# A change to a kernel

A Trainium2 kernel in Tile. Each change is traced through the code before it is run; then its result is given, and at the end why.

## The inputs

From the reference program:

~~~python
D_MODEL = 1024
BATCH = 1
SEQ = 512
DEPTH = 2
GRID_W = 64
CTX_LEN = 256
HEAD_DIM = 64
NA_HEADS = 8
NA_WIDTH = NA_HEADS * HEAD_DIM
WIN_R = 8
WIN_C = 16
GQA_Q_HEADS = 8
GQA_KV_HEADS = 2
GQA_GROUP = GQA_Q_HEADS // GQA_KV_HEADS
GQA_WIDTH = GQA_Q_HEADS * HEAD_DIM
GQA_KV_WIDTH = GQA_KV_HEADS * HEAD_DIM
Q_BLOCK = 128
ROPE_THETA = 10000.0
ROT_AXIS = HEAD_DIM // 2
EPS = 1e-6
SPLIT_SIZES = (NA_WIDTH, NA_WIDTH, GQA_KV_WIDTH, GQA_KV_WIDTH,
               NA_WIDTH, GQA_WIDTH, NA_WIDTH, GQA_WIDTH, D_MODEL, D_MODEL)
KV_COLS = 2 * NA_WIDTH + 2 * GQA_KV_WIDTH
IN_COLS = sum(SPLIT_SIZES)
kernel_name = "hybrid_na_gqa_prefix_dit"
_drawn_inputs = setup_inputs
def setup_inputs(seed: int = 0) -> dict:
    key = jax.random.key(seed)
    ks = jax.random.split(key, 16)
    f32 = jnp.float32
    nrm = lambda k, shape, s: jax.random.normal(k, shape, f32) * s
    return {
        "x": nrm(ks[0], (BATCH, SEQ, D_MODEL), 1.0),
        "c": nrm(ks[1], (BATCH, D_MODEL), 1.0),
        "ctx": nrm(ks[2], (BATCH, CTX_LEN, D_MODEL), 1.0),
        "c_ctx": nrm(ks[3], (D_MODEL,), 1.0),
        "w_ada": nrm(ks[4], (DEPTH, D_MODEL, 3 * D_MODEL), D_MODEL ** -0.5),
        "b_ada": nrm(ks[5], (DEPTH, 3 * D_MODEL), 0.02),
        "norm_g": 1.0 + nrm(ks[6], (DEPTH, D_MODEL), 0.05),
        "w_in": nrm(ks[7], (DEPTH, D_MODEL, IN_COLS), D_MODEL ** -0.5),
        "q_norm_a": 1.0 + nrm(ks[8], (DEPTH, HEAD_DIM), 0.05),
        "k_norm_a": 1.0 + nrm(ks[9], (DEPTH, HEAD_DIM), 0.05),
        "q_norm_b": 1.0 + nrm(ks[10], (DEPTH, HEAD_DIM), 0.05),
        "k_norm_b": 1.0 + nrm(ks[11], (DEPTH, HEAD_DIM), 0.05),
        "rpb": nrm(ks[12], (DEPTH, NA_HEADS, 2 * WIN_R - 1, 2 * WIN_C - 1), 0.1),
        "w_o_a": nrm(ks[13], (DEPTH, NA_WIDTH, D_MODEL), NA_WIDTH ** -0.5),
        "w_o_b": nrm(ks[14], (DEPTH, GQA_WIDTH, D_MODEL), GQA_WIDTH ** -0.5),
        "w_out": nrm(ks[15], (DEPTH, D_MODEL, D_MODEL), D_MODEL ** -0.5),
    }
def setup_inputs(seed=0):
    import zlib
    import numpy as np
    out = dict(_drawn_inputs(seed))
    spreads = {}
    factors = {'b_ada': 3.645,
     'norm_g': 3.98,
     'q_norm_a': 8.0,
     'k_norm_a': 8.0,
     'q_norm_b': 8.0,
     'k_norm_b': 8.0,
     'rpb': 8.0}
    for name, (base, spread) in spreads.items():
        noise = np.random.default_rng([zlib.crc32(name.encode()), seed]).standard_normal(out[name].shape)
        drawn = base * np.exp(spread * noise) if base else spread * noise
        out[name] = __import__('jax').numpy.asarray(drawn.astype(out[name].dtype))
    for name, factor in factors.items():
        out[name] = (out[name] * factor).astype(out[name].dtype)
    return out
~~~

## The kernel

This version passes the check below. Parts that the changes do not touch are left out, as marked.

~~~python
from contextlib import ExitStack
import concourse.bass as bass
import concourse.tile as tile
from concourse import mybir
from concourse._compat import with_exitstack
F32 = mybir.dt.float32
F32R = mybir.dt.float32r
BF16 = mybir.dt.bfloat16
AF = mybir.ActivationFunctionType
ALU = mybir.AluOpType
AX = mybir.AxisListType.X
DM = 1024
NLAT = 512
NCTX = 256
NTOK = NLAT + NCTX
HD = 64
GRID_W = 64
ROWS = 8
KT = DM // 128
EPS = 1e-6
NEG = -1.0e30
NP_NA = (7, 8)
STAGE_T = (1, 2)
NP_GQ = (10, 11)
NT_NA, NT_GQ = 2, 2
NA_POOL = (1, 3)
GQ_POOL = (1, 3)
GATES = (3, 3)
PRE_NA, PRE_GQ = 1, 2
ON_PE, ON_DVE = mybir.EngineType.PE, mybir.EngineType.DVE
ON_ACT, ON_POOL, ON_SP = mybir.EngineType.Activation, mybir.EngineType.Pool, mybir.EngineType.SP
AT = (2, 3)
PARTS = ((0, 1), (1, 2), (2, 3), (3, 5), (5, 7), (7, 8))
PART_AT = (0, 0, 1, 2, 3, 5)
TURN = (0, 2)
AKG, YB = ((0, 1, 2), (3, 4, 5)), 5
WT = (0, 1)
XB, RX = 6, 2
C_AK, C_AV, C_BKV, C_AQ, C_BQ, C_AZ, C_BZ, C_GA, C_GB = (
    0, 512, 1024, 1280, 1792, 2304, 2816, 3328, 4352)
def R(ap):
    return ap.bitcast(F32R)
def F(ap):
    return ap.bitcast(F32)
@with_exitstack
def hybrid_kernel(es: ExitStack, tc, x, ctx, cvec, w_ada, w_ada0, small, gvec, w_in, w_o_a, w_o_b, w_out,
                  bias_int, bias_edge, rope, ident_d, out):
    nc = tc.nc
    V, S, G, T = nc.vector, nc.scalar, nc.gpsimd, nc.tensor
    cp = es.enter_context(tc.tile_pool(name="cp", bufs=1))
    bigp = es.enter_context(tc.tile_pool(name="bigp", bufs=9))
    wp = es.enter_context(tc.tile_pool(name="wp", bufs=8))
    sp = es.enter_context(tc.tile_pool(name="sp", bufs=3))
    ztp = es.enter_context(tc.tile_pool(name="ztp", bufs=2))
    drp = es.enter_context(tc.tile_pool(name="drp", bufs=1, space=bass.MemoryType.DRAM))
    uid = [0]
    def nm(s):
        uid[0] += 1
        return f"{s}_{uid[0]}"
    def big(name):
        return bigp.tile([128, 3072], F32, tag="big", name=nm(name))
    pm = {}
    def ps_pool(stack, kind, bufs, cols):
        pool = tc.tile_pool(name=nm("ps" + kind), bufs=bufs, space=bass.MemoryType.PSUM, reuse_waits="tile")
        pm[kind] = (stack.enter_context(pool), cols)
# ... lines 66 to 68 left out
    def open_ps(x=0, **kinds):
        if "es" in pm:
            pm["es"].close()
        pm["es"] = ExitStack()
        pm["n"], pm["i"] = x + 1, 0
        if x:
            kinds["x"] = (x, 512)
        for kind, (bufs, cols) in kinds.items():
            ps_pool(pm["es"], kind, bufs, cols)
    def psw(n=512, kind="w"):
        if kind == "w":
            kind = "f" if pm["i"] % pm["n"] == 0 else "x"
            pm["i"] += 1
        pool, cols = pm[kind]
        return pool.tile([128, cols], F32, tag=kind, name=nm("ps" + kind))[:, :n]
    x0, ctx0 = x[0], ctx[0]
    o_lat = out[0].rearrange("(r c) d -> c r d", c=GRID_W)
    xs1 = drp.tile([NLAT, DM], F32, name="xs1")
    zs = drp.tile([128, 4, NTOK], F32, name="zs")
    gd = [drp.tile([16, 128], F32, name=f"gd{i}") for i in range(2)]
    cd = drp.tile([16, 128], F32, name="cd")
    gs = [drp.tile([128, 4, NTOK], F32, name=f"gs{c}") for c in range(4)]
    def x_src(t):
        if t < 4:
            return x0[128 * t:128 * t + 128, :]
        return ctx0[(t - 4) * 128:(t - 3) * 128, :]
    es_n = ExitStack()
    open_ps(x=5)
    ident = cp.tile([128, 128], F32, name="ident")
    st_es = ExitStack()
    stp = st_es.enter_context(tc.tile_pool(name="stp", bufs=1))
    crow = stp.tile([16, 128], F32, name="crow")
    stg = stp.tile([68, 128], F32, name="stg")
# ... lines 102 to 104 left out
    npool = es_n.enter_context(tc.tile_pool(name="nrm", bufs=2, reuse_waits="tile"))
    def load_x(t):
        xe = npool.tile([128, DM + 1], F32, tag="x", name=nm("x"), bufs=XB)
        G.memset(xe[:, DM:DM + 1], (DM * EPS) ** 0.5)
        xe0.append(xe)
        xts0.append(xe[:, 0:DM])
        nc.sync.dma_start(xts0[t], x_src(t))
# ... lines 112 to 117 left out
    def ada_load(k):
        w = (npool.tile([128, 2048], F32, tag="rawx", name=nm("rawx"), bufs=RX) if k % 2 == 0
             else big("rawy")[:, 0:2048])
        nc.sync.dma_start(w, w_ada0[k])
        ada_w[k] = w
    def raw_tile():
        return wp.tile([128, 512], F32, tag="raw", name=nm("raw"), bufs=3)
    def load_raw(k):
        raw0.append(raw_tile())
        nc.sync.dma_start(raw0[k], w_in[0][128 * k:128 * k + 128, C_AK:C_AK + 512])
# ... lines 128 to 134 left out
    ehalf = cp.tile([128, 32], F32, name="ehalf")
    G.memset(ehalf, -0.5)
    cth = stp.tile([16, 128], F32, name="cth")
    csl = stp.tile([16, 128], F32, name="csl")
    asum = cp.tile([128, 24, 2, 2], F32, name="asum")
    scol = stp.tile([128, 8, 32], F32, name="scol")
    gcol = cp.tile([128, 68], F32, name="gcol")
    bsc = cp.tile([128, 2, 8], F32, name="bsc")
    g32 = cp.tile([128, 2, 8], F32, name="g32")
    zero = stp.tile([128, 256], F32, name="zero")
# ... lines 145 to 147 left out
    def wake(n, cols):
        pt = psw(512, "t")
        for i in range(n):
            T.matmul(pt[:, :cols], zero[:, 0:128], zero[:, :cols], start=True, stop=True)
    def tanh():
        S.activation(cth, crow, AF.Tanh, scale=0.5)
    def silu():
        V.scalar_tensor_tensor(csl, cth, 1.0, crow, ALU.add, ALU.mult)
        V.tensor_scalar(csl, csl, 0.5, None, ALU.mult)
    def silu_b():
        pt = psw(16, "t")
        T.transpose(pt, csl, ident[0:16, 0:16])
        V.tensor_copy(scol[:, :, 0:2], pt.rearrange("p (v k) -> p k v", v=2))
    def constants():
        pt = psw(68, "t")
        T.transpose(pt, stg, ident[0:68, 0:68])
        V.tensor_copy(gcol, pt)
        V.tensor_scalar(bsc, gcol[:, 0:32].rearrange("p (l a k) -> p l a k", l=2, a=2)[:, :, 1, :], 1.0, None, ALU.add)
        V.tensor_scalar(g32, gcol[:, 32:48].rearrange("p (l k) -> p l k", l=2), 32.0, None, ALU.mult)
    modc = cp.tile([128, 2, 2, 16], F32, name="modc")
    def mod_finish(l, sums, k0, k1):
        n = k1 - k0
        sh, sc = modc[:, l, :, k0:k1], modc[:, l, :, 8 + k0:8 + k1]
        row = lambda a: a.unsqueeze(1).to_broadcast([128, 2, n])
        V.tensor_tensor(sh, sums[:, 0].rearrange("p k v -> p v k"), row(gcol[:, 16 * l + k0:16 * l + k1]), ALU.add)
        if n == 1:
            V.scalar_tensor_tensor(sc, sums[:, 1].rearrange("p k v -> p v k"), bsc[:, l, k0:k1],
                                   row(g32[:, l, k0:k1]), ALU.add, ALU.mult)
        else:
            V.tensor_tensor(sc, sums[:, 1].rearrange("p k v -> p v k"), row(bsc[:, l, k0:k1]), ALU.add)
            V.tensor_tensor(sc, sc, row(g32[:, l, k0:k1]), ALU.mult)
    ada_row = []
    def ada_part(q):
# ... lines 181 to 183 left out
        ws = [(ada_w[k].rearrange("p (i n) -> p i n", n=256 * m), i) for k in range(k0, k1) for i in range(8 // m)]
# ... lines 185 to 187 left out
        def rest():
            row = npool.tile([128, 512], F32, tag="row", name=nm("row"), bufs=1)
            S.copy(row[:, :256 * m], pt)
            ada_row.append(row)
        return rest
    def ada_turn(q):
# ... lines 194 to 199 left out
        def rest():
            sums = npool.tile([128, 2, 2, 2], F32, tag="sums", name=nm("sums"))
            V.tensor_reduce(sums.rearrange("p a f v -> p (a f) v") if m == 2 else sums[:, :, 0],
                            pt.rearrange("p (f j v) -> p f v j", f=2 * m, j=4)[:, :, 0:2, :], AX, ALU.add)
            mod_finish(0, sums[:, :, 0:m], k0, k1)
        return rest
    def ada_steps(l, tiles, halves, nv, pool):
        cb = {}
        def load(h):
            cb[h] = pool.tile([128, 2, 512], F32, tag="cb", name=nm("cb"), bufs=1)
            for v in range(nv):
                src = cd[8 * v + 4 * h:8 * v + 4 * h + 4].rearrange("k p -> (k p)").unsqueeze(0)
                nc.sync.dma_start(cb[h][:, v, :], src.to_broadcast([128, 512]))
        def load_tile(h, i):
            cb["w"] = pool.tile([128, 512], F32, tag="rawb", name=nm("rawb"), bufs=2)
            nc.sync.dma_start(cb["w"], w_ada[l, h, i])
        def dot(h, i, v):
            if v == 0:
                load_tile(h, i)
            w = cb["w"]
            o = w if v == nv - 1 else pool.tile([128, 512], BF16, tag="junk", name=nm("junk"), bufs=1)
            behind(ON_DVE, lambda: V.tensor_tensor_reduce(o, w, cb[h][:, v, :], 1.0, 0.0, ALU.mult, ALU.add,
                                                          asum[:, i, h, v:v + 1]))
# ... lines 223 to 226 left out
    def ada_sum(a, b, nv):
        s = sp.tile([128, b - a, 2], F32, tag="as", name=nm("as"), bufs=1)
        V.tensor_tensor(s[:, :, 0:nv], asum[:, a:b, 0, 0:nv], asum[:, a:b, 1, 0:nv], ALU.add)
        return s
    def ada_mod(l):
        mod_finish(l, ada_sum(0, 16, 2).rearrange("p (a k) v -> p a k v", a=2), 0, 8)
    def ada_gate(l, nv):
        g = sp.tile([128, 2, 8], F32, tag="ag", name=nm("ag"), bufs=1)
        n = 8 * nv
        V.tensor_tensor(g[:, 0:nv], ada_sum(16, 24, nv)[:, :, 0:nv].rearrange("p k v -> p v k"),
                        gcol[:, 52 + 8 * l:60 + 8 * l].unsqueeze(1).to_broadcast([128, nv, 8]), ALU.add)
        V.tensor_scalar(g[:, 0:nv], g[:, 0:nv], 0.5, None, ALU.mult)
        nc.sync.dma_start(gd[l][0:n].rearrange("n p -> p n"), g[:, 0:nv].rearrange("p v k -> p (v k)"))
    def make_hx(l, t, xt, hx, pool):
        full = pool.tile([128, 8, 128], F32, tag="full", name=nm("full"), bufs=2)
        ss = sp.tile([128, 1], F32, tag="ss1", name=nm("ss1"))
        S.activation(full.rearrange("p a b -> p (a b)"), xt, AF.Square, accum_out=ss)
        G.tensor_scalar(ss, ss, DM * EPS, None, ALU.add)
        G.tensor_tensor(ss, ss, ehalf[:, 0:1], ALU.pow)
        y = pool.tile([128, DM], F32, tag="y", name=nm("y"), bufs=1)
        V.tensor_scalar(y, xt, ss, None, ALU.mult)
        v = 0 if t < 4 else 1
        full = pool.tile([128, 8, 128], F32, tag="full", name=nm("full"), bufs=2)
        for h in range(2):
            pt = psw(512, "t")
            for k in range(4):
                T.transpose(pt[:, 128 * k:128 * k + 128], y[:, 512 * h + 128 * k:512 * h + 128 * k + 128], ident)
            for k in range(4):
                kk = 4 * h + k
                S.activation(full[:, kk, :], pt[:, 128 * k:128 * k + 128], AF.Identity,
                             bias=modc[:, l, v, kk:kk + 1], scale=modc[:, l, v, 8 + kk:9 + kk])
            hi = hx[0][h].rearrange("p (k n) -> p k n", k=4)[:, :, 128 * t:128 * t + 128]
            lo = hx[1][h].rearrange("p (k n) -> p k n", k=4)[:, :, 128 * t:128 * t + 128]
            V.tensor_copy(R(hi), full[:, 4 * h:4 * h + 4, :])
            V.tensor_tensor(R(lo), full[:, 4 * h:4 * h + 4, :], hi, ALU.subtract)
    def start_ss(t):
        junk = npool.tile([128, DM + 1], F32, tag="junk", name=nm("junk"), bufs=1)
        ss = npool.tile([128, 1], F32, tag="ss0", name=nm("ss0"), bufs=XB)
        S.activation(junk, xe0[t], AF.Square, accum_out=ss)
        def scale(h):
            V.tensor_scalar(xts0[t][:, 512 * h:512 * h + 512], xts0[t][:, 512 * h:512 * h + 512], ss, None, ALU.mult)
        def rest():
            G.tensor_tensor(ss, ss, ehalf[:, 0:1], ALU.pow)
            scale(0)
            return lambda: scale(1)
        return rest
    def start_turn(t, h):
        pt = psw(512, "t")
        for k in range(4):
            T.transpose(pt[:, 128 * k:128 * k + 128], xts0[t][:, 512 * h + 128 * k:512 * h + 128 * k + 128], ident)
        return lambda copy: copy(yT[h].rearrange("p (k n) -> p k n", k=4)[:, :, 128 * t:128 * t + 128],
                                 pt.rearrange("p (k n) -> p k n", k=4))
    def start_mod(k, n0, n1, eng=None):
        d = yT[k // 4].rearrange("p (k n) -> p k n", k=4)[:, k % 4, :]
        hi, lo = hx_k(hx0, 0, k), hx_k(hx0, 1, k)
        for v, (c0, c1) in enumerate(((n0, min(n1, 512)), (max(n0, 512), n1))):
            if c0 < c1:
                V.tensor_scalar(d[:, c0:c1], d[:, c0:c1], modc[:, 0, v, 8 + k:9 + k], modc[:, 0, v, k:k + 1],
                                ALU.mult, ALU.add)
        S.copy(R(hi[:, n0:n1]), d[:, n0:n1])
        return lambda e: e.tensor_tensor(R(lo[:, n0:n1]), d[:, n0:n1], hi[:, n0:n1], ALU.subtract)
    def split_hi(raw):
        hi = wp.tile([128, 512], F32R, tag="whi", name=nm("whi"), bufs=8)
        S.copy(hi, raw)
        return hi
    def split_lo(raw, hi, eng):
        lo = wp.tile([128, 512], F32R, tag="wlo", name=nm("wlo"), bufs=8)
        eng.tensor_tensor(lo, raw, F(hi), ALU.subtract)
        return hi, lo
    def load_w(src, col0, n, nk, lo_eng, k0=0, own=None, bufs=8):
        pool, x = (wp, "") if own is None else (own, "x")
        res = []
        for k in range(k0, k0 + nk):
            raw = raw_tile()
            nc.sync.dma_start(raw[:, :n], src[128 * k:128 * k + 128, col0:col0 + n])
            hi = pool.tile([128, 512], F32R, tag="whi" + x, name=nm("whi"), bufs=bufs)
            S.copy(hi[:, :n], raw[:, :n])
            lo = pool.tile([128, 512], F32R, tag="wlo" + x, name=nm("wlo"), bufs=bufs)
# ... lines 305 to 308 left out
    def load_w2(src, col0, nk, lo_eng):
        res = []
        for i in range(nk // 2):
            raw = raw_tile()
            nc.sync.dma_start(raw.rearrange("p (k n) -> p k n", k=2),
                              src[256 * i:256 * i + 256, col0:col0 + 256].rearrange("(k p) n -> p k n", k=2))
            hi = wp.tile([128, 512], F32R, tag="whi", name=nm("whi"), bufs=8)
            S.copy(hi, raw)
            lo = wp.tile([128, 512], F32R, tag="wlo", name=nm("wlo"), bufs=8)
            lo_eng(i).tensor_tensor(lo, raw, F(hi), ALU.subtract)
            res += [(hi[:, c:c + 256], lo[:, c:c + 256]) for c in (0, 256)]
        return res
    pool_lo = lambda k: G
    bq_lo = lambda k: G if k % 4 == 0 else V
    mix_lo = lambda k: V if k % 2 == 1 else G
    def hx_k(hx, part, k):
        return hx[part][k // 4].rearrange("p (k n) -> p k n", k=4)[:, k % 4, :]
    def mm3(ps, lhs, rhs, first, last):
        T.matmul(ps, lhs[0], rhs[0], start=first, stop=False)
        T.matmul(ps, lhs[0], rhs[1], start=False, stop=False)
        T.matmul(ps, lhs[1], rhs[0], start=False, stop=last)
    def tok_mm(ps, w, n, a, t, k0, k1):
        for k in range(k0, k1):
            hi, lo = a(0, k), a(1, k)
            mm3(ps, (R(hi[:, 128 * t:128 * t + 128]), R(lo[:, 128 * t:128 * t + 128])),
                (w[k][0][:, :n], w[k][1][:, :n]), k == 0, k == KT - 1)
    def tok_proj(w, n, a, t, evac):
        ps = psw(n)
        tok_mm(ps, w, n, a, t, 0, KT)
        evac(t, ps)
        turn_late(hp["lag"])
    def chan_proj(w, f, a, n0, n1, evac):
        ps = psw(n1 - n0)
        nk = len(w)
        for k in range(nk):
            hi, lo = a(0, k), a(1, k)
            mm3(ps, (w[k][0][:, 128 * f:128 * f + 128], w[k][1][:, 128 * f:128 * f + 128]),
                (R(hi[:, n0:n1]), R(lo[:, n0:n1])), k == 0, k == nk - 1)
        evac(f, n0, n1, ps)
    hp = {"late": [], "lag": 0}
    def behind(engine, fn):
        ins = nc.cur_bb.bb.instructions
        n = len(ins)
        last = next((i.name for i in ins[::-1] if i.engine == engine), None)
        fn()
        for i in nc.cur_bb.bb.instructions[n:]:
            if i.engine == engine:
                if last is not None:
                    tc.add_manual_dep(i, last, mybir.DependencyInfo(
                        mybir.DependencyClass.NoSync, mybir.DependencyReason.DATA), reason="program order")
                last = i.name
    def turn_late(n):
        while len(hp["late"]) > n:
            behind(ON_PE, hp["late"].pop(0))
    def run(fill, n):
        for _ in range(min(n, len(fill))):
            fill.pop(0)()
    def open_heads(stack, name, bufs):
        hp["p"] = stack.enter_context(tc.tile_pool(name=name, bufs=bufs, reuse_waits="tile"))
        hp["sq"] = [hp["p"].tile([128, 8, HD + 1], F32, name=nm("sq"), bufs=1) for _ in range(2)]
        for sq in hp["sq"]:
            V.memset(sq[:, :, HD:HD + 1], HD * EPS)
    def head_ss(ps, nh, ss):
        sq = hp["sq"][0]
        hp["sq"].reverse()
        S.activation(sq[:, :nh, 0:HD], ps.rearrange("p (h d) -> p h d", d=HD), AF.Square)
        V.tensor_reduce(ss, sq[:, :nh], AX, ALU.add)
    def head_pow(ss, n):
        G.tensor_tensor(ss, ss, ehalf[:, :n], ALU.pow)
    def head_rstd(ps, nh):
        ss = sp.tile([128, 8], F32, tag="ss8", name=nm("ss8"))
        head_ss(ps, nh, ss[:, :nh])
        head_pow(ss[:, :nh], nh)
        return ss[:, :nh]
    def mul_heads(dst, ps, rs, nh):
        V.tensor_tensor(dst.rearrange("p (h d) -> p h d", d=64),
                        ps.rearrange("p (h d) -> p h d", d=64),
                        rs.unsqueeze(2).to_broadcast([128, nh, 64]), ALU.mult)
    def to_channels(*a):
        hp["late"].append(lambda: turn(*a))
    def turn(y, npair, dst, t, perm, g):
        n = 128 * npair
        pt = psw(n, "t")
# ... lines 392 to 408 left out
    def evac_na(dst, perm, g, bufs=2, copy=None):
        def f(t, ps):
            y = hp["p"].tile([128, 512], F32, tag="y", name=nm("y"), bufs=bufs)
            if copy is not None:
                copy(t)(y, ps)
                ps = y
            rs = head_rstd(ps, 8)
            mul_heads(y, ps, rs, 8)
            to_channels(y, 4, dst, t, perm, g)
        return f
    def split_v(ps, hi, lo, hi_src=None):
        S.copy(R(hi), ps)
        V.tensor_tensor(R(lo), ps, hi, ALU.subtract)
    def evac_va(dsts):
        def f(t, ps):
            d = dsts[t // 3].rearrange("p (t n) -> p t n", t=3)[:, t % 3, :]
            d = d.rearrange("p (r q d) -> p r q d", q=4, d=64)
            s = ps.rearrange("p (r e d) -> p r e d", e=2, d=64)
            hi, lo = d[:, :, 0:4:3, :], d[:, :, 1:3, :]
            split_v(s, hi, lo)
        return f
    def rope_heads(npair, ps, rs, ta, tb, dst, t):
        nh, n = 2 * npair, 128 * npair
        y = hp["p"].tile([128, 512], F32, tag="ry", name=nm("ry"), bufs=2)
        mul_heads(y[:, :n], ps, rs, nh)
        r = hp["p"].tile([128, n], F32, tag=f"rr{npair}", name=nm("rr"), bufs=4 if npair == 1 else 3)
# ... lines 435 to 443 left out
    def layer(l, hx, nxt, start):
        first = l == 0
# ... lines 446 to 449 left out
        W = w_in[l]
        nv = 2 if first else 1
        def gate_steps(halves, pool):
            return (ada_steps(l, range(16, 24), halves, nv, pool)
                    + ([lambda: ada_gate(l, nv)] if 1 in halves else []))
        gq = gcol[:, 48 + 2 * l:49 + 2 * l]
        gk = cp.tile([128, 1], F32, name=nm("gk"))
        def scale_gk():
            V.tensor_scalar(gk, gcol[:, 49 + 2 * l:50 + 2 * l], 8.0, None, ALU.mult)
        if not first:
            scale_gk()
        att = {}
        def fill_chunks(col0, dst, spill, silu, eng):
            def evac(f, n0, n1, ps):
                if spill is None:
                    d = dst().rearrange("p (f n) -> p f n", f=4)[:, f, n0:n1]
                else:
                    d = ztp.tile([128, 512], F32, tag="zt", name=nm("zt"))[:, :n1 - n0]
                S.activation(d, ps, AF.Tanh, scale=0.5)
                if silu:
                    V.scalar_tensor_tensor(d, d, 1.0, ps, ALU.add, ALU.mult)
                if spill is not None:
                    nc.sync.dma_start(spill[:, f, n0:n1], d)
            res = []
            for i in range(2):
                st = {}
                def ld(i=i, st=st):
                    st["w"] = load_w2(W, col0 + 256 * i, KT, eng)
                res.append((ld, [lambda f=f, n0=n0, n1=n1, i=i, st=st:
                                 chan_proj(st["w"], f, a_hx, n0, n1, lambda f, a, b, ps: evac(2 * i + f, a, b, ps))
                                 for f in range(2) for n0, n1 in spans]))
            return res
        def in_order(chunks):
            res = [ld for ld, _ in chunks[:2]]
            for i, (_, pieces) in enumerate(chunks):
                res += pieces
                if i + 2 < len(chunks):
                    res.append(chunks[i + 2][0])
            return res
        tg = [None] * 4
        n_na = GATES[l]
        def g_chunks(c):
            col0 = (C_GA, C_GB, C_GA + 512, C_GB + 512)[c]
            return fill_chunks(col0, None, gs[c], False, mix_lo)
        gated = {}
        def hilo_tiles(name):
            return [big(name + part).rearrange("p (f n) -> p f n", f=4) for part in "hl"]
        def hilo(src, dst, fs, lo_eng=G):
            sv = src.rearrange("p (f n) -> p f n", f=4)
            for f in fs:
                S.copy(R(dst[0][:, f, :ntok]), sv[:, f, :ntok])
                lo_eng.tensor_tensor(R(dst[1][:, f, :ntok]), sv[:, f, :ntok], dst[0][:, f, :ntok], ALU.subtract)
        def load_tg(c):
            nc.sync.dma_start(tg[c].rearrange("p (f n) -> p f n", f=4)[:, :, :ntok], gs[c][:, :, :ntok])
        def o_chunks(br, prepare, evac):
            src = (w_o_a if br == "a" else w_o_b)[l]
            act = lambda part, k: gated[br][part][:, k, :]
            res = []
            for i in range(4):
                st = {}
                def ld(i=i, st=st):
                    st["w"] = load_w2(src, 256 * i, 4, mix_lo)
                pieces = [lambda f=f, n0=n0, n1=n1, i=i, st=st:
                          chan_proj(st["w"], f, act, n0, n1, lambda f, a, b, ps: evac(2 * i + f, a, b, ps))
                          for f in range(2) for n0, n1 in spans]
                res.append((ld, ([prepare] if i == 0 and prepare else []) + pieces))
            return res
        def prepare():
            gated["a"] = hilo_tiles("ga")
            hilo(za, gated["a"], range(4))
            for c in (0, 2):
                tg[c] = big("tg")
                load_tg(c)
        def tg_part(c, f, n0, n1):
            return tg[2 * (f // 4) + c].rearrange("p (f n) -> p f n", f=4)[:, f % 4, n0:n1]
        def evac_a(f, n0, n1, ps):
            a = tg_part(0, f, n0, n1)
            V.scalar_tensor_tensor(a, a, 1.0, ps, ALU.add, ALU.mult)
        bgp_es = ExitStack()
        kav = big("ka").rearrange("p (j n) -> p j n", j=4)
        if first:
# ... lines 531 to 536 left out
            def evac_ak(ts):
                n = 8 * len(ts)
                ss = sp.tile([128, 32], F32, tag="ss32", name=nm("ss32"), bufs=1)
                for i, t in enumerate(ts):
                    y = hp["p"].tile([128, 512], F32, tag="y", name=nm("y"), bufs=YB)
                    (V.tensor_copy if t % 2 else S.copy)(y, pss[t])
                    head_ss(y, 8, ss[:, 8 * i:8 * i + 8])
                    ys.append(y)
                head_pow(ss[:, :n], n)
                for i, t in enumerate(ts):
                    mul_heads(ys[t], ys[t], ss[:, 8 * i:8 * i + 8], 8)
                    to_channels(ys[t], 4, kav, t, False, gk)
            evac_ak(AKG[0])
            hp["lag"] = 4
            bg = ada_steps(1, range(16), (0,), 2, hp["p"])
        else:
            open_heads(bgp_es, f"cp{l}", 1)
            w = load_w(W, C_AK, 512, KT, mix_lo)
            hp["lag"] = 2
            for t in range(6):
                tok_proj(w, 512, a_hx, t, evac_na(kav, False, gk, 4))
            bg = gate_steps((0, 1), hp["p"])
            run(bg, 1)
        per_bg = -(-len(bg) // (3 + qt))
        va = [big("va0"), big("va1")]
        w = load_w(W, C_AV, 512, KT, mix_lo)
        for t in range(6):
            tok_proj(w, 512, a_hx, t, evac_va(va))
            if first:
                if t == 0:
                    for ts in AKG[1:]:
# ... lines 568 to 571 left out
        qav = big("qa").rearrange("p (j n) -> p j n", j=4)
        w = load_w(W, C_AQ, 512, KT, mix_lo, own=hp["p"])
        za = big("za")
        fill = fill_chunks(C_AZ, lambda: za, None, True, mix_lo) + fill_chunks(C_BZ, None, zs, True, mix_lo)
        gates = []
        for c in range(4):
# ... lines 578 to 580 left out
        for t in range(qt):
            tok_proj(w, 512, a_hx, t, evac_na(qav, True, gq, YB if first else 4))
            run(bg, per_bg)
        run(bg, len(bg))
# ... lines 585 to 589 left out
        if True:
            def softmax_tail(p, n, r, pieces, eng=None):
                V.reciprocal(r, r)
                for i, (c0, c1) in enumerate(pieces):
                    if eng is None:
                        V.tensor_scalar(p[:, c0:c1], p[:, c0:c1], r[:, i:i + 1], 0.5, ALU.mult, ALU.mult)
                    else:
                        G.tensor_scalar(r[:, i:i + 1], r[:, i:i + 1], 0.5, None, ALU.mult)
                        G.tensor_tensor(p[:, c0:c1], p[:, c0:c1],
                                        r[:, i:i + 1].to_broadcast([128, c1 - c0]), ALU.mult)
            def transpose_split(blocks, n0=0, n1=512):
                att["turn"] += 1
                pt = psw(512, "s" if att["spare"] and att["turn"] % 2 else "t")
                for src, c0 in blocks:
                    if c0 is None:
                        T.transpose(pt.rearrange("p (s n) -> p s n", n=64)[:, 0:8:7, :], src, ident)
                    else:
                        T.transpose(pt[:, c0:c0 + 128], src, ident)
                if att["spare"]:
                    hi, lo = R(p_tile()[:, 0:512]), R(p_tile()[:, 0:512])
                else:
                    hi = att["p"].tile([128, 512], F32R, tag="pth", name=nm("pth"), bufs=att["nt"])
                    lo = att["p"].tile([128, 512], F32R, tag="ptl", name=nm("ptl"), bufs=att["nt"])
                S.copy(hi[:, n0:n1], pt[:, n0:n1])
                V.tensor_tensor(lo[:, n0:n1], pt[:, n0:n1], F(hi[:, n0:n1]), ALU.subtract)
                return hi, lo
            def head_out(po, e, dst, eng=None):
                n = dst.shape[-1]
                m, o = 64 * e, 64 * (1 - e)
                t1 = att["p"].tile([128, 512], F32, tag="ho", name=nm("ho"), bufs=1)
                S.copy(t1[m:m + 64, :n], po[o:o + 64, :n])
                V.tensor_tensor(t1[m:m + 64, :n], po[m:m + 64, :n], t1[m:m + 64, :n], ALU.add)
                (eng or G).tensor_tensor(dst, dst, t1[m:m + 64, :n], ALU.mult)
            def rows(a, half):
                return a[64 * half:64 * half + 64]
            def k_tile(e, zero):
                kh = att["p"].tile([128, 768], F32R, tag=f"kh{e}", name=nm("kh"), bufs=1)
                kl = att["p"].tile([128, 768], F32R, tag=f"kl{e}", name=nm("kl"), bufs=1)
                if zero:
                    V.tensor_scalar(rows(kl, 1 - e).rearrange("p (a b) -> p a b", b=128),
                                    rows(ident, 1 - e).unsqueeze(1).to_broadcast([64, 6, 128]),
                                    0.0, None, ALU.mult)
                return kh, kl
            def stage_k(src, e, kh, kl, dup):
                k = rows(src, e)
                V.tensor_copy(rows(kh, e), k)
                S.copy(rows(kh, 1 - e), k)
                G.tensor_tensor(rows(kl, e), k, F(rows(kh, e)), ALU.subtract)
                if dup:
                    S.copy(rows(kl, 1 - e), F(rows(kl, e)))
            def stage_q(src, e):
                n = 768 if first else 512
                qs = att["p"].tile([128, n], F32R, tag=f"qs{e}", name=nm("qs"), bufs=1)
                q = rows(src, e)[:, :n]
                S.copy(rows(qs, e), q)
                V.tensor_tensor(rows(qs, 1 - e), q, F(rows(qs, e)), ALU.subtract)
                return qs
            def scores(ps, q, kh, kl, cuts):
                for c0, n, sl in cuts:
                    T.matmul(ps[:, c0:c0 + n], q, sl(kh), start=True, stop=False)
                    T.matmul(ps[:, c0:c0 + n], q, sl(kl), start=False, stop=True)
            def cut(a, b):
                return lambda k: k[:, a:b]
            def ctx_scores(q, kh, kl):
# ... lines 654 to 657 left out
                mx = sp.tile([128, 2], F32, tag="mx", name=nm("mx"), bufs=8)
                V.tensor_reduce(mx, pss.rearrange("p (i n) -> p i n", i=2), AX, ALU.max, negate=True)
                p = p_tile()
                r = sp.tile([128, 2], F32, tag="r", name=nm("r"), bufs=8)
# ... lines 662 to 666 left out
            def ctx_values(p, vsl, dst, e):
                hi, lo = transpose_split(
                    [(p[:, 256 * i + 128 * k:256 * i + 128 * k + 128], 256 * k + 128 * i)
                     for k in range(2) for i in range(2)])
                po = psw(256, "v")
                for k in range(2):
                    T.matmul(po, vsl(4 + k), hi[:, 256 * k:256 * k + 256], start=k == 0, stop=False)
                    T.matmul(po, vsl(4 + k), lo[:, 256 * k:256 * k + 256], start=False, stop=k == 1)
                head_out(po, e, dst)
            def p_tile():
                return att["p"].tile([128, att["w"]], F32, tag="p", name=nm("p"), bufs=att["np"])
            def ps_score(n=512):
                return psw(n, "s")
            def open_att(name, width, n_p, n_t):
                st = ExitStack()
                att["p"] = st.enter_context(tc.tile_pool(name=name, bufs=2, reuse_waits="tile"))
                att["w"], att["np"], att["nt"], att["turn"], att["spare"] = width, n_p, n_t, 0, False
                return st
            open_ps(x=1, s=(3, 512), v=(1, 512))
            na_es = open_att(f"na{l}", 512, NP_NA[l], NT_NA)
            bint = att["p"].tile([128, 512], F32, tag="bint", name=nm("bint"), bufs=1)
            bedg = att["p"].tile([128, 512], F32, tag="bedg", name=nm("bedg"), bufs=1)
            V.memset(bint[:, 256:512], 0.0)
            V.memset(bedg[:, 256:512], 0.0)
            V.memset(bedg[0:64, 128:256], NEG)
            V.memset(bedg[64:128, 0:128], NEG)
            def load_bias(h):
                nc.sync.dma_start(bint[:, 0:256], bias_int[l, h])
                for i in range(2):
                    nc.sync.dma_start(bedg[64 * i:64 * i + 64, 128 * i:128 * i + 128],
                                        bias_edge[l, h, 64 * i:64 * i + 64])
            def na_scores(h, q, kh, kl):
                load_bias(h)
                ps_ = []
                for i in range(4):
# ... lines 702 to 705 left out
                    else:
                        o = 128 * (i - 1)
                        step = 512 - o
                        def sl(k, o=o, step=step):
                            a = k[:, o:o + 256]
                            return bass.AP(tensor=a.tensor, offset=a.offset,
                                           ap=[a.ap[0], [step, 2], [1, 256]])
                        for kk, b in ((kh, True), (kl, False)):
                            T.matmul(pss.rearrange("p (s n) -> p s n", s=2), qi, sl(kk), start=b, stop=not b)
                    p = p_tile()
                    mx = sp.tile([128, 2], F32, tag="mx", name=nm("mx"), bufs=8)
                    V.tensor_tensor_reduce(p[:, :512], pss, bedg if i == 0 else bint, -1.0, 3e38,
                                           ALU.add, ALU.min, mx[:, 0:1])
                    r = sp.tile([128, 2], F32, tag="r", name=nm("r"), bufs=8)
                    S.activation(p[:, :512], p[:, :512], AF.Exp, bias=mx[:, 0:1], scale=-1.0,
                                 accum_out=r[:, 0:1])
                    softmax_tail(p, 512, r[:, 0:1], [(0, 512)], G if i in NA_POOL else None)
                    ps_.append(p)
                    run(att["bg"], 1)
                return ps_
            def na_values(h, ps_):
                pe, p0, p1, p2 = ps_
                e = h % 2
                def vsl(t):
                    d = va[t // 3].rearrange("p (t n) -> p t n", t=3)[:, t % 3, :]
                    return R(d[:, 128 * h:128 * h + 128])
                po = psw(512, "v")
                for k in range(2):
                    c0 = 256 + 128 * k
                    hi, lo = transpose_split(
                        [(pe[:, c0:c0 + 128], None)]
                        + [(pp[:, c0:c0 + 128], 64 + 128 * i) for i, pp in enumerate((p0, p1, p2))])
                    T.matmul(po, vsl(4 + k), hi, start=k == 0, stop=False)
                    T.matmul(po, vsl(4 + k), lo, start=False, stop=False)
                hi, lo = transpose_split([(pe[:, 0:128], None), (p0[:, 0:128], 64), (p0[:, 128:256], 192),
                                          (p1[:, 0:128], 320)], 0, 448)
                for a in (hi, lo):
                    T.matmul(po[:, 0:192], vsl(0), a[:, 0:192], start=False, stop=False)
                    T.matmul(po[:, 64:320], vsl(1), a[:, 192:448], start=False, stop=False)
                hi, lo = transpose_split([(pe[:, 128:256], None), (p1[:, 128:256], 64), (p2[:, 0:128], 192),
                                          (p2[:, 128:256], 320)], 64, 512)
                for a in (hi, lo):
                    T.matmul(po[:, 192:448], vsl(2), a[:, 64:320], start=False, stop=False)
                    T.matmul(po[:, 320:512], vsl(3), a[:, 320:512], start=False, stop=a is lo)
                zv = za.rearrange("p (f n) -> p f n", f=4)
                head_out(po, e, zv[64 * e:64 * e + 64, h // 2, 0:512], V if h == 7 else G)
                return vsl
            def pipeline(fill, spread, scores_of, values_of, last=None, bg=[]):
                n = len(fill)
                prev = None
                for h in range(8):
                    att["bg"] = bg if h > 3 or pm["n"] == 1 else []
                    st = scores_of(h)
                    if prev is not None:
                        values_of(h - 1, prev)
                    run(fill, len(fill) - (n - n * min(h + 1, spread) // spread))
                    prev = st
                if last is not None:
                    run(fill, len(fill))
                    last()
                run(bg, len(bg))
                att["spare"] = True
                values_of(7, prev)
                run(fill, len(fill))
            akt = [k_tile(e, True) for e in range(2)]
            def na_first(h):
                j, e = h // 2, h % 2
                kh, kl = akt[e]
                stage_k(kav[:, j, :], e, kh, kl, False)
                q = stage_q(qav[:, j, :], e)
                ps_ = na_scores(h, q, kh, kl)
                return ps_, ctx_scores(q, kh, kl) if first else None
            def values_of(dst, f):
                def g(h, st):
                    vsl = f(h, st[0])
                    if first:
                        e = h % 2
                        zv = dst.rearrange("p (f n) -> p f n", f=4)
                        ctx_values(st[1], vsl, zv[64 * e:64 * e + 64, h // 2, 512:768], e)
                return g
            bg = gate_steps((0,), att["p"]) if first else []
            pipeline(fill, 9, na_first, values_of(za, na_values), bg=bg)
            na_es.close()
# ... lines 789 to 791 left out
            tabs = hp["p"].tile([128, 2, 2, 4, 64], F32, name=nm("tabs"), bufs=1)
            cosn = hp["p"].tile([128, 512], F32, tag="cosn", name=nm("cosn"), bufs=1)
            cosn = cosn.rearrange("p (a t n) -> p a t n", a=2, t=4)
            nc.sync.dma_start(cosn, rope)
            gbc = hp["p"].tile([128, 2, 64], F32, name=nm("gbc"), bufs=1)
            nc.sync.dma_start(gbc, gvec[:, 128 * l:128 * l + 128].to_broadcast([128, 128]))
            V.tensor_scalar(gbc[:, 1, :], gbc[:, 1, :], 8.0, None, ALU.mult)
            def make_tabs(i):
                for j in range(2):
                    V.tensor_tensor(tabs[:, i, j], cosn[:, j],
                                    gbc[:, i, :].unsqueeze(1).to_broadcast([128, 4, 64]), ALU.mult)
            make_tabs(1)
            vb = big("vb")[:, 0:2304].rearrange("p (t h n) -> p t h n", t=6, h=2)
            kbv = hp["p"].tile([128, 1, 768], F32, name=nm("kb"), bufs=1)
            gk = R(big("gk")).rearrange("p (a n) -> p a n", a=4)
            gkt = [(gk[:, 2 * e], gk[:, 2 * e + 1]) for e in range(2)]
            def evac_bkv(t, ps):
                rs = head_rstd(ps[:, 0:128], 2)
                if t < 4:
                    rope_heads(1, ps[:, 0:128], rs, tabs[:, 1, 0, t], tabs[:, 1, 1, t], kbv, t)
                else:
                    rope_heads(1, ps[:, 0:128], rs, gbc[:, 1, :], None, kbv, t)
                s = ps[:, 128:256].rearrange("p (h d) -> p h d", d=64)
                d = vb[:, t].rearrange("p h (q d) -> p h q d", d=64)
                S.copy(R(d[:, :, 0, :]), s)
                S.copy(R(d[:, :, 2, :]), s)
                V.tensor_tensor(R(d[:, :, 1, :]), s, d[:, :, 0, :], ALU.subtract)
            bg = []
            w = load_w2(W, C_BKV, KT, mix_lo)
            w_q = load_w(W, C_BQ, 512, 4, bq_lo) + load_w(W, C_BQ, 512, 4, bq_lo, 4, hp["p"], 4)
            hp["lag"] = 3
# ... lines 823 to 831 left out
            def evac_bq(t, ps):
                rs = head_rstd(ps, 8)
                if t < 4:
                    rope_heads(4, ps, rs, tabs[:, 0, 0, t], tabs[:, 0, 1, t], qbv, t)
                else:
                    rope_heads(4, ps, rs, gbc[:, 0, :], None, qbv, t)
# ... lines 838 to 851 left out
            def gq_scores(q, kh, kl):
                ps_ = []
                for i in range(4):
# ... lines 855 to 858 left out
                    mx = sp.tile([128, 2], F32, tag="mx", name=nm("mx"), bufs=8)
                    V.tensor_reduce(mx[:, 0:1], pss, AX, ALU.max, negate=True)
                    r = sp.tile([128, 2], F32, tag="r", name=nm("r"), bufs=8)
# ... lines 862 to 868 left out
                def vsl(t):
                    return R(vb[:, t, kv, 64 * e:64 * e + 128])
# ... lines 871 to 879 left out
            def gq_first(h):
                kh, kl = gkt[h // 4]
                q = stage_q(qbv[:, h // 2, :], h % 2)
                ps_ = gq_scores(q, kh, kl)
                return ps_, ctx_scores(q, kh, kl) if first else None
            def early():
                for c in (1, 3):
                    tg[c] = big("tg")
                    load_tg(c)
                gated["b"] = hilo_tiles("gb")
                hilo(zb, gated["b"], range(3))
# ... lines 891 to 893 left out
        with tc.tile_pool(name=f"mrg{l}", bufs=1, reuse_waits="tile") as mp:
            open_ps(x=5)
            extra = lambda name: mp.tile([128, 3072], F32, tag="extra", name=nm(name))
            gv = mp.tile([128, nv, DM], F32, tag="gate", name=nm("gate"), bufs=1)
            for v in range(nv):
                src = gd[l][8 * v:8 * v + 8].rearrange("k p -> (k p)").unsqueeze(0)
                nc.sync.dma_start(gv[:, v, :], src.to_broadcast([128, DM]))
            hilo(zb, gated["b"], [3], V)
            mg = []
            def evac_b(f, n0, n1, ps):
                a, b = tg_part(0, f, n0, n1), tg_part(1, f, n0, n1)
                V.scalar_tensor_tensor(b, b, 1.0, ps, ALU.add, ALU.mult)
                V.tensor_tensor(a, a, b, ALU.add)
                hi, lo = [m[:, f % 4, n0:n1] for m in mg[f // 4]]
                S.copy(R(hi), a)
                V.tensor_tensor(R(lo), a, hi, ALU.subtract)
            chunks = o_chunks("b", None, evac_b)
            chunks[0][0]()
            for i in range(4):
# ... lines 913 to 916 left out
                for piece in chunks[i][1]:
                    piece()
            nt = 6 if first else 4
            xv = [a.rearrange("p (t n) -> p t n", t=3) for a in (big("xt0"), extra("xt1"))]
            xts = []
            for t in range(nt):
                xt = xv[t // 3][:, t % 3, :]
                nc.sync.dma_start(xt, x_src(t) if first else xs1[128 * t:128 * t + 128, :])
                xts.append(xt)
            a_m = lambda part, k: mg[k // 4][part][:, k % 4, :]
            bg = ada_steps(1, range(16), (1,), 2, mp) + [lambda: ada_mod(1)] if first else []
            run(bg, 1)
            per_bg = -(-len(bg) // nt)
            for n in range(2):
                w = load_w(w_out[l], 512 * n, 512, KT, mix_lo)
                def evac_o(t, ps, n=n):
                    cs = slice(512 * n, 512 * n + 512)
                    t1 = mp.tile([128, 512], F32, tag="t1", name=nm("t1"), bufs=2)
                    V.tensor_tensor(t1, ps, gv[:, 0 if t < 4 else 1, cs], ALU.mult)
                    xt = xts[t]
                    V.tensor_tensor(xt[:, cs], xt[:, cs], t1, ALU.add)
                    if not first:
                        nc.sync.dma_start(o_lat[16 * t:16 * t + 16][:, :, cs], xt[:, cs])
                    elif n == 1:
                        if t < 4:
                            nc.sync.dma_start(xs1[128 * t:128 * t + 128, :], xt)
                        late.append(lambda: make_hx(1, t, xt, nxt(), mp))
                late = []
                for t in range(nt):
                    tok_proj(w, 512, a_m, t, evac_o)
                    run(bg, per_bg)
                    run(late, len(late) - 1)
                run(late, len(late))
    def in_turn(fn):
        for e in (ON_PE, ON_DVE, ON_ACT, ON_POOL, ON_SP):
            fn = lambda e=e, fn=fn: behind(e, fn)
        fn()
    def start():
        w, pss, later = [], [], list(range(3, 6))
        def prod(k, t, part=None):
            if len(pss) <= t:
                pss.append(psw())
            hi, lo = [R(hx_k(hx0, i, k)[:, 128 * t:128 * t + 128]) for i in range(2)]
            if part != 1:
                T.matmul(pss[t], hi, w[k][0], start=k == 0, stop=False)
                T.matmul(pss[t], hi, w[k][1], start=False, stop=False)
            if part != 0:
                T.matmul(pss[t], lo, w[k][0], start=False, stop=k == KT - 1)
        def body():
            half1, los = [], []
            def split_w(k, hi):
                w.append(split_lo(raw0[k], hi, V))
                if k + 3 < KT:
                    load_raw(k + 3)
            wake(6, 256)
# ... lines 972 to 1103 left out
    def nxt():
        if not hx1:
            hx1.extend([[big("hx") for _ in range(2)] for _ in range(2)])
        return hx1
    layer(0, hx0, nxt, start)
    layer(1, hx1, None, None)
_INS = ['x', 'ctx', 'cvec', 'w_ada', 'w_ada0', 'small', 'gvec', 'w_in', 'w_o_a', 'w_o_b', 'w_out',
        'bias_int', 'bias_edge', 'rope', 'ident']
_OUTS = [((1, 512, 1024), 'float32')]
# ... lines 1113 to 1142 left out
    cs, sn = [], []
# ... lines 1144 to 1152 left out
def kernel(**inputs):
# ... lines 1154 to 1161 left out
    for name in _INS:
        a = _np.ascontiguousarray(inputs[name])
        arrays[f"in_{name}_dram"] = a
        args.append(nc.dram_tensor(f"in_{name}_dram", a.shape, _mybir.dt.from_np(a.dtype), kind="ExternalInput").ap())
    for i, (shape, dtype) in enumerate(_OUTS):
        dt = _mybir.dt.from_np(_np.dtype(dtype))
        args.append(nc.dram_tensor(f"out_{i}_dram", shape, dt, kind="ExternalOutput").ap())
# ... lines 1169 to 1174 left out
~~~

## The check

Each version is built for the chip and then run in the instruction-level simulator with its race detector on. The run must end, and the outputs must be finite and agree with the reference within bounds. A version can fail by a data race, a semaphore race, a deadlock, NaN or inf, wrong values, a read of memory that it has not written, or a refusal by the build. The simulator fills memory that was never written with NaN and refuses most reads of bytes that still belong to an earlier tile. Tile gives a tile its slot at its first write; tiles of one tag take their slots in the order in which the code first writes them, while other ready work may be reordered; a deadlock over slots is found when the kernel is built. The race detector takes semaphore waits and drains, with what follows from them, as order. Queue order serves between TensorE's matmuls and transposes, except in the row-tile case below; on another engine it does not order a compute instruction's write after an earlier compute instruction's read, whatever the distance. It also counts as data races, when nothing orders them, two engines on one PSUM bank and 32-partition quadrant, reads included; two matmuls from different row tiles of one tiling mode into one bank and quadrant; and two Pool instructions in which different Q7 cores both read or both write the same 16 partitions, the cores being counted from each operand's start partition. A wait on an engine's compute instruction covers its earlier compute instructions. Most reads of SBUF or PSUM bytes last written under another tensor's name are refused, padding included.

## Change 1, to the kernel above

~~~diff
--- before.py
+++ after.py
@@ -605,7 +605,7 @@
                         T.transpose(pt.rearrange("p (s n) -> p s n", n=64)[:, 0:8:7, :], src, ident)
                     else:
                         T.transpose(pt[:, c0:c0 + 128], src, ident)
-                if att["spare"]:
+                if att["spare"] > 1:
                     hi, lo = R(p_tile()[:, 0:512]), R(p_tile()[:, 0:512])
                 else:
                     hi = att["p"].tile([128, 512], F32R, tag="pth", name=nm("pth"), bufs=att["nt"])
@@ -680,7 +680,7 @@
             def open_att(name, width, n_p, n_t):
                 st = ExitStack()
                 att["p"] = st.enter_context(tc.tile_pool(name=name, bufs=2, reuse_waits="tile"))
-                att["w"], att["np"], att["nt"], att["turn"], att["spare"] = width, n_p, n_t, 0, False
+                att["w"], att["np"], att["nt"], att["turn"], att["spare"] = width, n_p, n_t, 0, 0
                 return st
             open_ps(x=1, s=(3, 512), v=(1, 512))
             na_es = open_att(f"na{l}", 512, NP_NA[l], NT_NA)
@@ -756,6 +756,7 @@
                 for h in range(8):
                     att["bg"] = bg if h > 3 or pm["n"] == 1 else []
                     st = scores_of(h)
+                    att["spare"] = 2 if h == 7 and pm["n"] == 1 else 0
                     if prev is not None:
                         values_of(h - 1, prev)
                     run(fill, len(fill) - (n - n * min(h + 1, spread) // spread))
@@ -764,7 +765,7 @@
                     run(fill, len(fill))
                     last()
                 run(bg, len(bg))
-                att["spare"] = True
+                att["spare"] = 2
                 values_of(7, prev)
                 run(fill, len(fill))
             akt = [k_tile(e, True) for e in range(2)]
~~~

### Trace

1. The diff, hunk by hunk.
 - `transpose_split`: the SBUF branch test becomes `att["spare"] > 1`. The PSUM choice `"s" if att["spare"] and att["turn"] % 2 else "t"` stays. Tags touched: `p`, `pth`, `ptl`.
 - `open_att`: the initial `spare` goes from False to 0.
 - `pipeline`, inside the loop: after `scores_of(h)`, `spare` is 2 when `h == 7 and pm["n"] == 1`, else 0. This affects `values_of(6, prev)`.
 - `pipeline`, tail: True becomes 2 before `values_of(7, prev)`.

2. Do the type changes alter anything? `False` and 0 are both falsy. 2 is truthy for the PSUM choice and passes `> 1`, so the tail acts as True did. Hunks 1, 2 and 4 alone change nothing.

3. Where does hunk 3 fire? `pm["n"]` is `x + 1`. Neighbourhood attention calls `open_ps(x=1, s=(3, 512), v=(1, 512))`, so n is 2 there: `spare` stays 0 for h = 0..7 and the window phase is unaltered. The grouped-query `open_ps` is left out. The line `att["bg"] = bg if h > 3 or pm["n"] == 1 else []` tests for n == 1 in the shared `pipeline`, which only makes sense if grouped-query opens with x=0. So the changed call is `values_of(6, ...)` of the grouped-query phase, in both layers.

4. Count of `p` tiles at that call, layer 0. `gq_scores` runs `for i in range(4)` and returns a list of `p` tiles, four per head; its middle is left out. `ctx_scores`, called under `if first`, has `p = p_tile()`, one more. That makes 5 per head. At h = 7 the code order is: scores of 7 (5 tiles), then values of 6, whose 5 tiles are still unread. Live: 10. `NP_GQ = (10, 11)` gives 10 slots in layer 0, agreeing exactly with two heads in flight. Head 5's tiles are done, and their slots hold head 7.

5. The new request: the first `transpose_split` of `values_of(6)` now executes `R(p_tile()[:, 0:512]), R(p_tile()[:, 0:512])`. Its `hi` is an eleventh live tile of tag `p`, first written by `S.copy(hi[:, n0:n1], pt[:, n0:n1])`. Previously `hi` and `lo` came from `pth` and `ptl`, which have slots of their own. The new tile must get a slot freed by head 6 or head 7.

6. Can head 6 free one first? The `gq_values` body is partly left out. A score tile covers 128 queries by 768 keys (`kbv` is 768 wide; `vb` has six token tiles), and a split is 512 wide, four 128-query blocks for one key tile. One head thus takes six splits, each reading all four `p` tiles, so none is released before the sixth transpose. Head 6's context tile is read only by `ctx_values`, which `values_of` calls after `f(h, st[0])`.

7. Could TensorE run all six transposes ahead of the copies? Each needs its own PSUM tile until `S.copy` and the subtraction have read it. The Trainium skill's PSUM page gives 8 banks of 512 fp32. `open_ps(x=5)` leaves 3 banks for `f` and `t`; the window call has 1 + 3 + 1 beside the same 3, again 8. `f` needs at least one, so `t` has at most 2. Six splits alternate three on `t` and three on `s`. A 768-column score takes 2 banks, so with `v` at least 1, `s` has at most 2 tiles. At most four transposes can proceed; the fifth and sixth wait for `pt` slots.

8. Does the ring close? The fifth transpose waits for an early `pt`; that `pt` waits for its copy into `hi`; `hi` waits for a `p` slot; the slot waits for the sixth transpose. The `ctx_values` transposes also draw on tag `s`, behind these in first-write order. Head 7's tiles are read only in `values_of(7)`, after further `p` tiles. No member can move, whatever is reordered.

9. Layer 1, for completeness: 4 tiles per head, 8 live, 11 slots, so 3 remain. `hi`, `lo` and the next `hi` fit; the next `lo` takes the slot of the first `hi` after its matmuls. That closes. The tail call in layer 0 holds only head 7's 5 tiles, leaving 5, and also closes.

10. Other places: the `s` bank of head 6 is a fresh tile, written by TensorE and read as `t` was; `hi` and `lo` are written before the matmuls read them. No race or unwritten read appears.

11. Weighing: the one fault is the eleventh `p` tile in layer 0's grouped-query phase against 10 slots. It is met on every schedule, as the program is being scheduled, before any value exists. Its dependence on left-out lines is limited to the x=0 opening and the split loop, both fixed closely by printed constants. The forecast is a deadlock over slots.

Verdict before the run: it deadlocks (chance of passing: 5 in 100).

### Result

The version deadlocked.

~~~text
DeadlockException: Deadlock detected!
Tile pst_1319_6132 (needed by I-6133, InstMatmult from kernel.py::607) is waiting for a slot of tag 't' of pool 'pst_2' (bufs=2); all of that tag's slots are held by pst_1307_6088, pst_1313_6110.
Tile pss_1316_6121 (needed by I-6122, InstMatmult from kernel.py::607) is waiting for a slot of tag 's' of pool 'pss_857' (bufs=2); all of that tag's slots are held by pss_1304_6077, pss_1310_6099.
Tile p_1305_6082 (needed by I-6084, InstTensorCopy from kernel.py::613) is waiting for a slot of tag 'p' of pool 'gq0' (bufs=10); all of that tag's slots are held by p_1228_5793, p_1232_5805, p_1236_5818, p_1240_5830, p_1245_5845, p_1284_6017, p_1288_6029, p_1292_6042, p_1296_6054, p_1301_6069.
Tile whi_1412_6687 (needed by I-6688, InstTensorCopy from kernel.py::303) is waiting for a slot of tag 'whi' of pool 'wp' (bufs=8); all of that tag's slots are held by whi_1365_6352, whi_1368_6358, whi_1371_6364, whi_1374_6370, whi_1383_6446, whi_1386_6452, whi_1393_6526, whi_1396_6532.
Tile psf_1390_6490 (needed by I-6491, InstMatmult from kernel.py::327) is waiting for a slot of tag 'f' of pool 'psf_1' (bufs=1); all of that tag's slots are held by psf_1378_6376.
Tile raw_1420_6703 (needed by I-6704, InstDMACopy from kernel.py::301) is waiting for a slot of tag 'raw' of pool 'wp' (bufs=3); all of that tag's slots are held by raw_1411_6685, raw_1414_6691, raw_1417_6697.
If the tiles on a line above must be live at the same time, raise bufs= for their tag or give some of them another tag.
  line 1170, in kernel: with _tile.TileContext(nc, schedule_with_timeline_sim=True) as tc:
~~~

## Trying a fix

Step 8 found this ring: p_1305_6082 is its first hi, refused by the ten live p tiles of heads 6 and 7 in gq0; pss_1316_6121 and pst_1319_6132 are its fifth and sixth transposes. The 2 set at h == 7 must be 1: spare PSUM, with pth and ptl.

~~~diff
--- before.py
+++ after.py
@@ -757,5 +757,5 @@
                     att["bg"] = bg if h > 3 or pm["n"] == 1 else []
                     st = scores_of(h)
-                    att["spare"] = 2 if h == 7 and pm["n"] == 1 else 0
+                    att["spare"] = 1 if h == 7 and pm["n"] == 1 else 0
                     if prev is not None:
                         values_of(h - 1, prev)
~~~

With 1, values_of(6, prev) still alternates its transposes between s and t, but the > 1 test sends hi and lo to pth and ptl, whose two slots each are freed by matmuls needing no later transpose. No p tile is added while ten are live. The tail keeps 2 and holds five p tiles in layer 0. The s tiles come after head 7's scores. The remaining risk lies in left-out lines around the gq phase, and it is small. Chance of passing: 93 in 100.

The patched version passed the check.

The run confirms that with level 1 the build closes and the values hold in the simulator, though the patched version was not run on a chip. The patch cures the fault and keeps the spare PSUM choice. It gives up `p` tiles for head 6's splits, in layer 1 too, where step 9 counted room. That matmuls free `pth` and `ptl` was partly a guess at the left-out `gq_values`. The tail's assignment stays right; no other printed place needs mending.

## Why change 1 failed

The rule that decides the case comes from the check's text and the build's message: a tile takes its slot at its first write, and waits that close a ring over slots stop the build.

What protected these lines before the change was the place of the assignment. In the kernel above, `spare` becomes True only before `values_of(7, prev)`, when one head's tiles are live, so the splits of head 6 drew on `pth` and `ptl`, which hold no scores.

On a chip. The build stops while the instructions are being ordered, so no program exists and nothing reaches a chip.

The trace in hindsight. Steps 4, 5, 7 and 8 decided the case, and they hold. The message gives `t` and `s` two slots each and `f` one, matching the limits inferred in step 7.

Step 3's x=0 opening was inferred from left-out lines; the pool name `gq0` confirms that the grouped-query call of layer 0 is the one hit. Step 6's six splits rested partly on the left-out `gq_values`; the two waiting transposes agree with them. Step 9's claim that layer 1 closes with the level at 2 was never tested: the first build stopped on layer 0's ring, and the patched version uses level 1 in both layers.

Step 2 found that hunks 1, 2 and 4 alone change nothing. In the patched version the `> 1` test matters, since it separates the spare PSUM tiles from the `p` tiles.

To carry over. When a change makes a step draw scratch tiles from a tag that already holds pipelined data, count the tiles of every head still unread at that call against `bufs`. Then check whether the PSUM slots let enough transposes run ahead to free one.
